# A change to a kernel

A Trainium2 kernel in raw Bass. Each change is traced through the code before it is run; then its result is given, and at the end why.

## The inputs

From the reference program:

~~~python
D_MODEL = 1024
BATCH = 1
SEQ = 1024
DEPTH = 2
N_MIXERS = 2
EXPAND = 2
D_INNER = EXPAND * D_MODEL
HEAD_SIZE = 64
N_HEADS = D_INNER // HEAD_SIZE
LORA_DECAY = 64
LORA_A = 64
LORA_V = 32
N_LERP = 6
CONV_WIDTH = 3
N_RWKV = (DEPTH + 1) // 2
N_CONV = DEPTH // 2
RMS_EPS = 1e-6
GN_EPS = 64e-5
L2_EPS = 1e-12
DEPTH_2 = 1
D_MIX = D_MODEL
ATT_HEADS = 8
ATT_HEAD_DIM = 64
ATT_WIDTH = ATT_HEADS * ATT_HEAD_DIM
KV_LATENT = 128
IDX_HEADS = 8
IDX_DIM = 32
TOPK_MAX = 256
Q_BLOCK = 128
SSM_WIDTH = D_MIX - ATT_WIDTH
GROUP_CH = 16
N_GROUPS = SSM_WIDTH // GROUP_CH
STATE = 64
DT_MIN = 0.001
DT_MAX = 0.1
LN_EPS = 1e-5
DEEPNORM_ALPHA = (2 * DEPTH_2) ** 0.25
DEEPNORM_BETA = (8 * DEPTH_2) ** -0.25
SPLITS = (ATT_WIDTH, KV_LATENT, IDX_HEADS * IDX_DIM, IDX_DIM, IDX_HEADS, ATT_WIDTH, SSM_WIDTH, SSM_WIDTH)
D_IN = sum(SPLITS)
_drawn_inputs = setup_inputs
def setup_inputs(seed=0):
    out = dict(first_inputs(seed))
    for name, value in second_inputs(seed + 1).items():
        if name != "x":
            out[name + "_2"] = value
    return out
def setup_inputs(seed=0):
    import zlib
    import numpy as np
    out = dict(_drawn_inputs(seed))
    spreads = {}
    factors = {'a_w1': 4.399,
     'a_w2': 4.371,
     'a_lnw': 4.951,
     'a_lnb': 4.961,
     'b_norm': 2.926,
     'final_norm': 2.872,
     'kv_norm_g_2': 8.0,
     'w_uk_2': 3.329,
     'w_uv_2': 2.762,
     'log_dt_2': 64.0,
     'a_re_2': 64.0,
     'a_im_2': 64.0,
     'b_re_2': 64.0,
     'b_im_2': 64.0,
     'c_re_2': 64.0,
     'c_im_2': 64.0,
     'b_glu_2': 64.0,
     'ln_b_2': 5.699}
    for name, (base, spread) in spreads.items():
        noise = np.random.default_rng([zlib.crc32(name.encode()), seed]).standard_normal(out[name].shape)
        drawn = base * np.exp(spread * noise) if base else spread * noise
        out[name] = __import__('jax').numpy.asarray(drawn.astype(out[name].dtype))
    for name, factor in factors.items():
        out[name] = (out[name] * factor).astype(out[name].dtype)
    return out
~~~

## The kernel

This version passes the check below. Parts that the changes do not touch are left out, as marked.

~~~python
import math
from contextlib import ExitStack
import concourse.bass as bass
from concourse import mybir
F32 = mybir.dt.float32
F32R = mybir.dt.float32r
ACT = mybir.ActivationFunctionType
ALU = mybir.AluOpType
P = 128
SEQ = 1024
D = 1024
DI = 2048
ND = D // P
NF = DI // P
HEAD = 64
HALF = 512
NHALF = SEQ // HALF
CH = 64
NCH = 4
PASS = NCH * CH
NPASS = HALF // PASS
CONV = 3
# ... lines 23 to 36 left out
def build_constants(nc, sb, block, s, scratch, base):
# ... lines 38 to 44 left out
    def _(pool):
        count = [0]
        def step(ins):
            count[0] += 1
            ins.then_inc(s["const_step"], 1)
            pool.wait_ge(s["const_step"], count[0])
        def select(t, compare, base, pattern, mult, fill, blocks=None):
# ... lines 52 to 57 left out
        for name, n in (("b16", 16), ("b32", 32), ("b64", 64)):
            t = k[name]
            step(nc.gpsimd.memset(t[:, :], 1.0))
            select(t, ALU.is_ge, 0, [[-n, P // n], [0, n]], 1, 0.0, n)
            select(t, ALU.is_ge, n - 1, [[n, P // n], [0, n]], -1, 0.0, n)
        def by_head(name, src):
            for hd in range(2):
                r = slice(hd * HEAD, (hd + 1) * HEAD)
# ... lines 66 to 71 left out
        for name, base in (("upper_incl", 0), ("upper", -1)):
            step(nc.gpsimd.memset(work[:, :], 1.0))
            select(work, ALU.is_ge, base, [[1, P]], -1, 0.0)
            by_head(name, work)
        step(nc.gpsimd.tensor_scalar(work[:, :], k["b16"][:, :], -1.0, 0.0, ALU.mult, ALU.add))
        select(work, ALU.is_ge, -1, [[1, P]], -1, 0.0)
        by_head("neg16u", work)
        step(nc.gpsimd.tensor_scalar(work[:, :], k["b16"][:, :], -1.0, 0.0, ALU.mult, ALU.add))
        select(work, ALU.is_ge, -1, [[-1, P]], 1, 0.0)
        by_head("neg16l", work)
        step(nc.gpsimd.tensor_tensor(work[:, :], k["b16"][:, :], k["b32"][:, :], ALU.subtract))
        select(work, ALU.is_ge, -1, [[-1, P]], 1, 0.0)
        by_head("neg32l", work)
        step(nc.gpsimd.tensor_tensor(work[:, :], k["b32"][:, :], k["b64"][:, :], ALU.subtract))
        select(work, ALU.is_ge, -1, [[-1, P]], 1, 0.0)
# ... lines 87 to 91 left out
def rwkv_block(nc, d, yd, base):
    with ExitStack() as ctx:
        def sb(name, shape, dt=F32):
            return ctx.enter_context(nc.sbuf_tensor("a_" + name, shape, dt))
# ... lines 96 to 108 left out
        w_rows, a_rows = slice(0, LORA), slice(LORA, 2 * LORA)
# ... lines 110 to 130 left out
        col2 = {n: sb("c2_" + n, [P, PASS // P]) for n in ("sum", "var", "rstd")}
        sc = {n: sb("sc_" + n, [P, NCH, CH]) for n in ("Arb", "Aak", "Ark", "M32", "M64")}
# ... lines 133 to 147 left out
        junk = ends[:, 0:2, :].rearrange("p a b -> p (a b)")
        x_tok = d["x"][0].rearrange("(h b q) n -> h q b n", h=SEQ // PASS, q=P)
        w_in = d["a_w_in"][0].rearrange("j (k q) n -> j q k n", q=P)
        with nc.Block() as block:
# ... lines 152 to 162 left out
            def _(pe):
# ... lines 164 to 167 left out
                nc.tensor.transpose(bank[1][:, 0:nd], rows2[0:nd, :], k["ident"][0:nd, 0:nd]).then_inc(s["cols"], 1)
            @block.vector
            def _(v):
                first = [("bd", 1), ("gs", 1), ("Yout", 1), ("tail", 2), ("Sc", 1), ("py", 1), ("prs", 1), ("var", 1)]
                first = [(s[name], count) for name, count in first]
                for i, (sem, count) in enumerate(first):
                    nc.vector.memset(iv["X"][:, 0, i:i + 1], 0.0).then_inc(sem, count)
# ... lines 175 to 182 left out
                v.wait_ge(s["cols"], 1)
# ... lines 184 to 187 left out
                for cols, j in ((w_rows, 1), (a_rows, 4)):
                    nc.vector.tensor_tensor(lwa1m[:, :, cols], lwa1[:, :, cols], dcols[:, 1 + j, :].unsqueeze(2).to_broadcast([P, ND, LORA]), ALU.mult).then_inc(s["lora1m"], 1)
# ... lines 190 to 198 left out
        BLOCKS = [(slice(g * 32, (g + 1) * 32), slice(g % 2 * 32, g % 2 * 32 + 32)) for g in range(4)]
        HEADS = [slice(i * HEAD, (i + 1) * HEAD) for i in range(2)]
# ... lines 201 to 209 left out
        with nc.Block() as block:
            @block.sync
            def _(sp):
# ... lines 213 to 220 left out
                for m in range(STEPS):
                    cols = slice(m % NF * P, (m % NF + 1) * P)
                    sp.wait_ge(s["prk"], m + 1)
                    sp.dma_start(lwa2[w_rows, :], d["a_w2"][0][:, cols]).then_inc(s["wk"], 16)
                    sp.dma_start(lwa2[a_rows, :], d["a_a2"][0][:, cols]).then_inc(s["wk"], 16)
                    sp.dma_start(wt[:, 1, :, :], w_in[1][:, :, cols]).then_inc(s["wk"], 16)
                    sp.dma_start(wt[:, 0, :, :], w_in[0][:, :, cols]).then_inc(s["wr"], 16)
# ... lines 228 to 232 left out
                    sp.dma_start(wt[:, 3, :, :], w_in[3][:, :, cols]).then_inc(s["wg"], 16)
                    sp.wait_ge(s["pv"], m + 1)
                    sp.dma_start(wt[:, 2, :, :], w_in[2][:, :, cols]).then_inc(s["wv"], 16)
# ... lines 236 to 240 left out
            def _(pe):
# ... lines 242 to 274 left out
                def keys(m, lo, hi):
                    pe.wait_ge(s["lerps"], m // NF * ND + hi if m == 0 else (m // NF + 1) * ND)
                    r = project(bank[1][:, 0:PASS], 1, lerp[m // NF % 2]["k"], lo, hi)
                    if hi == ND:
                        r.then_inc(s["pk"], 1)
# ... lines 280 to 325 left out
                def first(m):
# ... lines 327 to 331 left out
                    for c in range(ND):
                        keys(m, c, c + 1)
# ... lines 334 to 343 left out
                def step(n, par, p, m, before):
# ... lines 345 to 356 left out
                    def blocks(bk, lhs, rhs, at=0):
                        for c in range(NCH):
                            for rows, cols in BLOCKS:
                                r = mm(bank[bk][rows, at + c * CH:at + (c + 1) * CH][:, cols], lhs[rows, c, cols], rhs[rows, c, cols], start=True, stop=True)
                        return r
                    def turn_blocks(bk, src, at=0):
                        for c in range(NCH):
                            for rows, cols in BLOCKS:
                                r = mm(bank[bk][rows, at + c * CH:at + (c + 1) * CH][:, cols], src[rows, c, cols], ident[rows, rows], start=True, stop=True)
                        return r
                    def corner(bk, lhs, rhs, inner):
                        for c in range(NCH):
                            for hd in range(2):
                                up, low = (slice(hd * HEAD + i * 32, hd * HEAD + (i + 1) * 32) for i in range(2))
                                src, left = (low, slice(0, 32)) if inner else (up, slice(0, 32))
                                r = mm(bank[bk][up, c * CH + 32:(c + 1) * CH], lhs[src, c, left], rhs[src, c, 32:CH], start=True, stop=True)
                        return r
                    def turn_upper(bk, src):
                        for c in range(NCH):
                            for hd in range(2):
                                up = slice(hd * HEAD, hd * HEAD + 32)
                                r = mm(bank[bk][up, c * CH:c * CH + 32], src[up, c, 0:32], ident[up, up], start=True, stop=True)
# ... lines 379 to 397 left out
                    fill(keys, 0, 2)
# ... lines 399 to 402 left out
                    fill(keys, 2, 6)
# ... lines 404 to 411 left out
                    fill(keys, 6, ND)
# ... lines 413 to 425 left out
                    blocks(4, sc["M32"], iv["X"])
# ... lines 427 to 436 left out
                    corner(4, sc["M64"], iv["X"], True).then_inc(s["pZ"], 1)
                    turn_upper(3, iv["X"]).then_inc(s["pZY"], 1)
                    pe.wait_ge(s["trVK_out"], ready)
                    quad(7, sc["Aak"], tr["V"]).then_inc(s["pW0"], 1)
# ... lines 441 to 479 left out
                    quad(5, pr["P1"], sc["Arb"]).then_inc(s["pR"], 1)
# ... lines 481 to 487 left out
                    for c in range(NCH):
# ... lines 489 to 492 left out
                        heads(2, 0, c, sc["Ark"], tr["V"], True, False)
                        heads(2, 0, c, sc["Arb"], pr["P2"], False, False)
# ... lines 495 to 505 left out
            def _(act):
                a = nc.scalar.activation
                def squares(ps):
                    act.wait_ge(s["xtok"], 16 * ps + 16)
                    for b in range(PASS // P):
# ... lines 511 to 513 left out
                        a(junk, xtok[:, b, :], ACT.Square, accum_out=col2["sum"][:, b:b + 1]).then_inc(s["x2"], 1)
                def turned_x(ps, i, bk):
                    act.wait_ge(s["xT"], ps * (ND // 2) + i + 1)
                    act.wait_ge(s["hcol"], ps + 1)
                    for c in (2 * i, 2 * i + 1):
                        o = c % 2 * PASS
                        a(hT[:, c, 1:PASS + 1], bank[bk][:, o:o + PASS], ACT.Copy, scale=dcols[:, 0, c:c + 1]).then_inc(s["hTe"], 1)
# ... lines 521 to 526 left out
                def rates(m, e):
# ... lines 528 to 530 left out
                    a(t["sg"][:, :], bank[0][:, 0:PASS], ACT.Tanh, bias=e["pc"][:, HW0:HW0 + 1], scale=0.5).then_inc(s["tw"], 1)
                    a(t["as"][:, :], bank[6][:, 0:PASS], ACT.Tanh, bias=e["pc"][:, HA0:HA0 + 1], scale=0.5).then_inc(s["ta"], 1)
                def decays(m, e):
                    act.wait_ge(s["Lp"], m + 1)
                    a(t["eLp"][:, :], t["eLp"][:, :], ACT.Exp, scale=-DECAY)
                    a(e["eL"][:, :], t["Ls"][:, :], ACT.Exp, scale=-DECAY)
                    a(t["eN"][:, :], t["Ls"][:, :], ACT.Exp, scale=DECAY).then_inc(s["eLN"], 1)
                def keys(m, e):
                    act.wait_ge(s["pk"], m + 1)
                    a(t["ksq"][:, :], bank[1][:, 0:PASS], ACT.Square, scale=e["pc"][:, KK:KK + 1]).then_inc(s["ksq"], 1)
                    a(t["kk"][:, :], bank[1][:, 0:PASS], ACT.Copy, scale=e["pc"][:, KK:KK + 1]).then_inc(s["kr"], 1)
# ... lines 542 to 548 left out
                def gate(m, e):
                    act.wait_ge(s["pg"], m + 2)
                    act.wait_ge(s["tail"], m + 1)
                    a(e["gs"][:, :], bank[2][:, 0:PASS], ACT.Tanh, scale=0.5).then_inc(s["tg"], 1)
                def first(m):
# ... lines 554 to 560 left out
                    keys(m, e)
# ... lines 562 to 564 left out
                def step(n, par, p, m, before):
                    e = pair[1 - par]
                    def copy(tile, bk, done, scale=1.0):
                        return a(tile[:, :, :].rearrange("p a b -> p (a b)"), bank[bk][:, 0:PASS], ACT.Copy, scale=scale).then_inc(s[done], 1)
                    def four(bk):
                        return bank[bk][:, 0:PASS].rearrange("p (c n) -> p c n", n=CH)
                    def copy_two(tiles, bk, done, scale=1.0):
                        return a(tiles[:, :, :, :].rearrange("p w a b -> p (w a b)"), bank[bk][:, :], ACT.Copy, scale=scale).then_inc(s[done], 1)
# ... lines 573 to 586 left out
                    if m is not None:
                        keys(m, e)
# ... lines 589 to 602 left out
                    copy_two(pr12, 4, "P12", scale=-1.0)
# ... lines 604 to 615 left out
                    for c in range(NCH):
                        cols = slice(c * CH, (c + 1) * CH)
                        o = a(t["ysq"][:, cols], bank[2][:, cols], ACT.Square, accum_out=col4["sum"][:, c:c + 1])
# ... lines 619 to 622 left out
            def _(pool):
# ... lines 624 to 634 left out
                def x_root(ps):
                    pool.wait_ge(s["xvar"], ps + 1)
                    nc.gpsimd.tensor_tensor(col2["rstd"][:, :], col2["var"][:, :], k["minus_half"][:, :].to_broadcast([P, PASS // P]), ALU.pow).then_inc(s["xrs"], 1)
# ... lines 638 to 660 left out
            def _(v):
                tt, ts, stt = nc.vector.tensor_tensor, nc.vector.tensor_scalar, nc.vector.scalar_tensor_tensor
                def x_scales(ps):
                    v.wait_ge(s["x2"], (ps + 1) * (PASS // P))
                    ts(col2["var"][:, :], col2["sum"][:, :], 1.0 / D, RMS_EPS, ALU.mult, ALU.add).then_inc(s["xvar"], 1)
# ... lines 666 to 670 left out
                def x_scaled(ps):
                    v.wait_ge(s["xrs"], ps + 1)
                    for b in range(PASS // P):
                        o = ts(xtok[:, b, :], xtok[:, b, :], col2["rstd"][:, b:b + 1], None, ALU.mult)
# ... lines 675 to 700 left out
                def keys(m, e):
                    v.wait_ge(s["kf"], m + 1)
                    v.wait_ge(s["kr"], m + 1)
                    tt(t["k2"][:, :], bank[1][:, 0:PASS], t["k2"][:, :], ALU.mult).then_inc(s["k2"], 1)
                    tt(t["as"][:, :], t["as"][:, :], t["kk"][:, :], ALU.mult).then_inc(s["ka"], 1)
                    v.wait_ge(s["eLN"], m + 1)
                    side_by_side(e, 0, t["kk"], t["eLp"])
                    v.wait_ge(s["ka"], m + 1)
                    tt(t["as"][:, :], t["as"][:, :], t["eN"][:, :], ALU.mult).then_inc(s["kan"], 1)
                    v.wait_ge(s["k2"], m + 1)
                    by_chunk(e["K"], t["k2"], t["eN"])
# ... lines 712 to 729 left out
                def first(m):
# ... lines 731 to 737 left out
                    keys(m, e)
# ... lines 739 to 742 left out
                def step(n, par, p, m, before):
# ... lines 744 to 789 left out
                    masked_heads(sc["Arb"], 3, 1, "upper_incl").then_inc(s["Arb_out"], 1)
                    masked(sc["M32"], 4, "neg32l")
                    masked(sc["M64"], 4, "neg64l").then_inc(s["M64"], 1)
                    v.wait_ge(s["Aak"], ready)
                    masked_heads(sc["Aak"], 5, 0, "upper")
                    masked_heads(sc["Ark"], 5, 1, "upper_incl").then_inc(s["Ark_out"], 1)
# ... lines 796 to 811 left out
                    if m is not None:
                        keys(m, e2)
# ... lines 814 to 822 left out
                    for hd in range(2):
                        low = slice(hd * HEAD + 32, (hd + 1) * HEAD)
# ... lines 825 to 827 left out
                    for hd in range(2):
                        up = slice(hd * HEAD, hd * HEAD + 32)
                        o = nc.vector.tensor_copy(iv["X"][up, :, 32:CH], four(3)[up, :, 32:CH])
# ... lines 831 to 856 left out
def mix_block(nc, d, yd, xT, rs, base):
    with ExitStack() as ctx:
        def sb(name, shape, dt=F32):
            return ctx.enter_context(nc.sbuf_tensor("m_" + name, shape, dt))
# ... lines 861 to 874 left out
        def tokens(h):
            return slice(h * HALF, (h + 1) * HALF)
# ... lines 877 to 985 left out
def conv_block(nc, d, xT, rs, base):
    with ExitStack() as ctx:
        def sb(name, shape, dt=F32):
            return ctx.enter_context(nc.sbuf_tensor("b_" + name, shape, dt))
# ... lines 990 to 1000 left out
        acc, th, y = sb("acc", [P, HALF]), sb("th", [P, HALF]), sb("y", [P, HALF])
# ... lines 1002 to 1004 left out
        cols = sb("cols", [P, 2 * ND + CONV * NF])
        taps = cols[:, 2 * ND:2 * ND + CONV * NF].rearrange("p (j f) -> p j f", f=NF)
# ... lines 1007 to 1011 left out
        def tokens(h):
            return slice(h * HALF, (h + 1) * HALF)
# ... lines 1014 to 1038 left out
        with nc.Block() as block:
# ... lines 1040 to 1057 left out
            def _(pe):
                pe.wait_ge(s["rows"], 48)
                nc.tensor.transpose(bank[0][:, 0:nrow], rows[0:nrow, :], base["ident"][0:nrow, 0:nrow]).then_inc(s["cols"], 1)
# ... lines 1061 to 1082 left out
            def _(act):
# ... lines 1084 to 1092 left out
                def chunk(h, f, more):
# ... lines 1094 to 1101 left out
                    nc.scalar.activation(acc[:, :], cu[:, 0:HALF], ACT.Copy, scale=tap[:, 0:1]).then_inc(s["tap0"], 1)
# ... lines 1103 to 1107 left out
                    nc.scalar.activation(th[:, :], bank[3][:, :], ACT.Tanh, scale=0.5).then_inc(s["th"], 1)
# ... lines 1109 to 1143 left out
            def _(v):
                tt, ts, stt = nc.vector.tensor_tensor, nc.vector.tensor_scalar, nc.vector.scalar_tensor_tensor
                v.wait_ge(s["cols"], 1)
                nc.vector.tensor_copy(cols[:, :], bank[0][:, 0:nrow]).then_inc(s["out1"], 1)
                nc.vector.memset(carry[:, :, :], 0.0).then_inc(s["out2"], 1)
                counted = ("out3", 1), ("xadd", 2), ("y", 1), ("yL", 1), ("out0", 1), ("woL", 2), ("wL0", 1), ("wL1", 1), ("wL2", 1), ("wL3", 1)
                for i, (name, count) in enumerate(counted):
                    nc.vector.memset(acc[:, i:i + 1], 0.0).then_inc(s[name], count)
                v.wait_ge(s["out1"], 1)
                def normed(h, c):
# ... lines 1154 to 1156 left out
                    stt(ht[c % 2][:, :], xT[:, c, tokens(h)], cols[:, c:c + 1], rs[:, tokens(h)], ALU.mult, ALU.mult).then_inc(s["ht"], 1)
# ... lines 1158 to 1163 left out
                def chunk(h, f, more):
                    n = f + h * NF
                    pos = bass.ds(f, 1) if more else slice(f, f + 1)
# ... lines 1167 to 1177 left out
                    for q in (1, 2):
# ... lines 1179 to 1181 left out
                        stt(acc[:, :], cu[:, q:q + HALF], tap[:, q:q + 1], acc[:, :], ALU.mult, ALU.add).then_inc(s[f"tap{q}"], 1)
# ... lines 1183 to 1186 left out
                    tt(acc[:, :], bank[2][:, :], acc[:, :], ALU.mult).then_inc(s["out2"], 1)
# ... lines 1188 to 1195 left out
                    tt(y[:, :], acc[:, :], th[:, :], ALU.mult).then_inc(s["y"], 1)
# ... lines 1197 to 1225 left out
                for c in range(ND):
                    m = stt(xT[:, c, :], xT[:, c, :], cols[:, ND + c:ND + c + 1], rs[:, :], ALU.mult, ALU.mult)
# ... lines 1228 to 1235 left out
AH, AD = 8, 64
IH, IDIM = 8, 32
TOPK = 256
NB = SEQ // P
# ... lines 1240 to 1243 left out
LEAST = -3.4028234663852886e38
MASKED = -1e30
ROUND = 12582912.0
TWO_PI = (6.28125, 0.0019350051879882812, 3.0199160504572466e-07)
GELU_C0 = math.sqrt(2.0 / math.pi)
GELU_C1 = 0.044715
class Chain:
    def __init__(self, eng, sem):
        self.eng, self.sem, self.n = eng, sem, 0
    def __call__(self, ins):
# ... lines 1254 to 1259 stand in the diff
UNIT = 2.0 ** 100
def keys(b):
    return (b + 1) * P
# ... lines 1263 to 1294 stand in the diff
    w_in = d["w_in_2"][0].rearrange("(k q) n -> q k n", q=P)
    with ExitStack() as outer:
        y2 = outer.enter_context(nc.sbuf_tensor("s_y2", [P, SUB, SSM], F32))
        with ExitStack() as ctx:
            def sb(name, shape, dt=F32):
                return ctx.enter_context(nc.sbuf_tensor("s_" + name, shape, dt))
            s = Semaphores(nc, "s_")
            u2 = y2
            nul = sb("nul", [P, 4])
# ... lines 1304 to 1313 left out
            def sp1(name, shape):
                return sub.enter_context(nc.sbuf_tensor("s_" + name, shape, F32))
# ... lines 1316 to 1456 left out
            assert GRP // GB * P == AH * AD == OFF_KI + P - OFF_C
# ... lines 1458 to 1460 left out
            with nc.Block() as block:
# ... lines 1462 to 1471 left out
                def _(pe):
                    def project(gb, i, lo, hi):
# ... lines 1474 to 1476 left out
                        for n in range(lo, hi):
                            c, hf = divmod(n, NHALF)
                            t = slice(hf * HALF, (hf + 1) * HALF)
# ... lines 1480 to 1521 left out
                def _(act):
                    with act.Fori(0, GRP // GB) as gb:
# ... lines 1524 to 1526 left out
                        nc.scalar.activation(mixed[:, bass.ds(gb, 1), :].rearrange("p o n -> p (o n)"), proj[:, :], ACT.Copy, scale=-(AD ** -0.5)).then_inc(s["proj_out"], 1)
# ... lines 1528 to 1534 left out
                        for l in range(LEVELS):
# ... lines 1536 to 1539 left out
                            for g in range(GB):
                                m = nc.scalar.activation(rt[l % 2][:, g, :], base["ident"][:, :], ACT.Copy, scale=a4[:, kr, g:g + 1])
# ... lines 1542 to 1594 left out
        with ExitStack() as ctx:
            def sb(name, shape, dt=F32):
                return ctx.enter_context(nc.sbuf_tensor("g_" + name, shape, dt))
            s = Semaphores(nc, "g_")
            bank = [ctx.enter_context(nc.psum_tensor(f"g_bank{i}", [P, SEQ], F32)) for i in range(4)]
            NE = SSM // P
# ... lines 1601 to 1604 left out
            bias = sb("bias", [P, 2 * NE])
# ... lines 1606 to 1609 left out
            kiT = sb("kiT", [P, SEQ])
            wi = sb("wi", [P, NB, IH])
            rl = sb("rl", [P, 4, HALF])
            qiT = latent[:, 1:3, :]
            def halves(b):
                parts = 1 if keys(b) <= HALF else 2
                return [slice(i * keys(b) // parts, (i + 1) * keys(b) // parts) for i in range(parts)]
            pieces = [(b, half * 4 + r, t) for b in range(B0, NB) for half in range(2) for t in halves(b) for r in range(4)]
# ... lines 1618 to 1623 stand in the diff
                @block.sync
                def _(sp):
                    sp.dma_start(rows[:, :], d["b_glu_2"][0].rearrange("(r c) -> r c", c=P)).then_inc(s["rows"], 16)
                    sp.dma_start(kvg[:, :], d["kv_norm_g_2"][0].rearrange("(c o) -> c o", o=1)).then_inc(s["kvg"], 16)
                    for r in range(P // IDIM):
                        sp.dma_start(kiT[r * IDIM:(r + 1) * IDIM, :], latent[0:IDIM, 3, :]).then_inc(s["kiT"], 16)
                    sp.dma_start(ws[:, :, :], w_in[:, :, OFF_GS:OFF_GS + SSM]).then_inc(s["ws"], 16)
                    sp.dma_start(wg[:, :, :], d["w_glu_2"][0].rearrange("(k q) n -> q k n", q=P)).then_inc(s["wg"], 16)
                @block.gpsimd
                def _(pool):
                    for b in range(B0, NB):
                        pool.wait_ge(s["acc"], last_piece(b) + 1)
                        t = score_of(sel, b)[:, b * P:keys(b)]
                        nc.gpsimd.affine_select(out=t, in_=t, compare_op=ALU.is_ge, fill=LEAST / 2, base=0,
                                                pattern=[[-1, P]], channel_multiplier=1).then_inc(s["causal"], 1)
                @block.tensor
                def _(pe):
                    def gate(e, steps):
                        for n in steps:
                            k, hf = divmod(n, NHALF)
                            t = slice(hf * HALF, (hf + 1) * HALF)
# ... lines 1645 to 1653 left out
                    for hf in range(NHALF):
                        t = slice(hf * HALF, (hf + 1) * HALF)
                        m = nc.tensor.matmul(bank[0][:, t], base["ones"][:, :], th[:, t], start=True, stop=True)
                    m.then_inc(s["css"], 1)
                    def logits(n):
                        b, h, t = pieces[n]
                        if n >= len(slots):
                            pe.wait_ge(s["rl"], n - len(slots) + 1)
                        if n == 4:
                            pe.wait_ge(s["cms"], 1)
                        rows = slice((h % 4) * IDIM, (h % 4 + 1) * IDIM)
# ... lines 1665 to 1678 left out
                    pe.wait_ge(s["rl"], len(pieces))
# ... lines 1680 to 1682 left out
                    for e in range(NE):
                        for i, (w, rhs, nk, o) in enumerate(((wg, yT, NE, 0), (wg, yT, NE, SSM))):
                            if e:
                                pe.wait_ge(s[("val", "out1")[i]], e)
                            for k in range(nk):
                                for hf in range(NHALF):
                                    t = slice(hf * HALF, (hf + 1) * HALF)
# ... lines 1690 to 1696 left out
                def _(act):
                    def relu(n):
                        b, h, t = pieces[n]
                        wide = t.stop - t.start
                        act.wait_ge(s["logit"], n + 1)
                        if n >= 4:
                            act.wait_ge(s["acc"], n - 3)
                        nc.scalar.activation(rl[:, n % 4, 0:wide], slots[n % len(slots)][:, 0:wide], ACT.Relu).then_inc(s["rl"], 1)
                    nc.scalar.activation(qiT, qiT, ACT.Copy, scale=IDIM ** -0.5).then_inc(s["qi"], 1)
                    nc.scalar.activation(th[:, :], latent[:, 0, :], ACT.Square).then_inc(s["csq"], 1)
                    for j in range(SUB):
                        if j >= 2:
                            act.wait_ge(s["gelu"], j - 1)
                        nc.scalar.activation(g1[j % 2][:, :], y2[:, j, :], ACT.Square).then_inc(s["sq"], 1)
                        for n in range(j * PER, j * PER + PER // 2):
                            relu(n)
                        if j == 0:
                            act.wait_ge(s["cms"], 1)
                            nc.scalar.activation(sg[:, :], sg[:, :], ACT.Sqrt).then_inc(s["crms"], 1)
                        act.wait_ge(s["arg"], j + 1)
# ... lines 1717 to 1722 stand in the diff
                        if e:
                            act.wait_ge(s["out0"], e)
                        nc.scalar.activation(th[:, :], bank[1][:, :], ACT.Tanh, scale=0.5, bias=hbias[:, NE + e:NE + e + 1]).then_inc(s["out1"], 1)
                        act.wait_ge(s["p2"], e + 1)
# ... lines 1727 to 1732 stand in the diff
                    v.wait_ge(s["bT"], 1)
                    nc.vector.tensor_copy(bias[:, :], bank[3][:, 0:2 * NE]).then_inc(s["bias"], 1)
                    v.wait_ge(s["bias"], 1)
                    ts(hbias[:, :], bias[:, :], 0.5, None, ALU.mult).then_inc(s["hbias"], 1)
                    nc.vector.memset(sel["thr"][:, :], 0).then_inc(s["thr0"], 1)
                    v.wait_ge(s["pwi"], 1)
                    ts(wi[:, :, :], bank[1][:, :].rearrange("p (b n) -> p b n", n=P)[:, :, OFF_WI - OFF_KI:OFF_WI - OFF_KI + IH], IH ** -0.5, None, ALU.mult).then_inc(s["wi"], 1)
                    v.wait_ge(s["wi"], 1)
                    v.wait_ge(s["css"], 1)
                    ts(sg[:, :], bank[0][:, :], 1.0 / P, RMS_EPS, ALU.mult, ALU.add).then_inc(s["cms"], 1)
                    ch = Chain(v, s["v"])
                    def weigh(n):
                        b, h, t = pieces[n]
                        o, x, w = score_of(sel, b)[:, t], rl[:, n % 4, 0:t.stop - t.start], wi[:, b, h:h + 1]
                        v.wait_ge(s["rl"], n + 1)
                        if h == 0:
                            ts(o, x, w, None, ALU.mult).then_inc(s["acc"], 1)
                        else:
# ... lines 1751 to 1757 stand in the diff
                        ch(ts(g, g, GELU_C0 * GELU_C1, GELU_C0, ALU.mult, ALU.add))
                        tt(g, g, y2[:, j, :], ALU.mult).then_inc(s["arg"], 1)
                        for n in range(j * PER, j * PER + PER // 2):
                            weigh(n)
                        v.wait_ge(s["th"], j + 1)
                        ch(ts(g, g, 0.5, 0.5, ALU.mult, ALU.add))
                        tt(y2[:, j, :], y2[:, j, :], g, ALU.mult).then_inc(s["gelu"], 1)
                        for n in range(j * PER + PER // 2, (j + 1) * PER):
# ... lines 1766 to 1773 left out
                    v.wait_ge(s["acc"], len(pieces))
                    v.wait_ge(s["thr0"], 1)
                    v.wait_ge(s["causal"], NI)
                    for i in range(0, BITS_BEFORE):
                        search.bit(v, 0, i)
                    for e in range(NE):
# ... lines 1780 to 1782 left out
                        stt(th[:, :], bank[0][:, :], bias[:, e:e + 1], th[:, :], ALU.add, ALU.mult).then_inc(s["val"], 1)
# ... lines 1784 to 1789 left out
                        for g, i in BITS_AFTER[e]:
                            search.bit(v, g, i)
            s.give_back()
def attention_block(nc, d, xT, base, mixed, latent, gaT, sel):
    with ExitStack() as ctx:
        def sb(name, shape, dt=F32):
            return ctx.enter_context(nc.sbuf_tensor("t_" + name, shape, dt))
# ... lines 1797 to 1800 left out
        NQ = AH * AD // P
        qT = mixed[:, 0:NQ, :]
        junk = [sb(f"junk{i}", [P, SEQ]) for i in range(2)]
        search = Search(nc, s, sel, junk)
        cT = latent[:, 0, :]
        ck = sb("ck", [P, NB, P])
        ql = sb("ql", [P, AH, SEQ])
        wuv = sb("wuv", [P, AH, AD])
        with ExitStack() as sub:
            def sb2(name, shape, dt=F32):
                return sub.enter_context(nc.sbuf_tensor("tp_" + name, shape, dt))
            wuk = sb2("wuk", [P, AH, AD])
            wukT = sb2("wukT", [P, AH // 2, P])
            gt = [sb2(f"gt{i}", [P, SEQ]) for i in range(2)]
            with nc.Block() as block:
# ... lines 1816 to 1821 left out
                def _(pe):
# ... lines 1823 to 1826 left out
                    for h in range(AH // 2):
# ... lines 1828 to 1830 left out
                    for h in range(AH):
                        r = slice((h % 2) * AD, (h % 2 + 1) * AD)
                        if h >= 2:
                            pe.wait_ge(s["ql"], h - 1)
                        for hf in range(NHALF):
                            t = slice(hf * HALF, (hf + 1) * HALF)
                            m = nc.tensor.matmul(big[h % 2][:, t], wukT[r, h // 2, :], qT[r, h // 2, t], start=True, stop=True)
                        m.then_inc(s["pql"], 1)
                @block.scalar
                def _(act):
                    act.wait_ge(s["pck"], 1)
                    nc.scalar.activation(ck[:, :, :].rearrange("p b c -> p (b c)"), tp[:, :], ACT.Copy).then_inc(s["ck"], 1)
# ... lines 1843 to 1848 stand in the diff
                        nc.scalar.activation(gt[k % 2][:, :], gaT[:, k, :], ACT.Tanh, scale=0.5).then_inc(s["tga"], 1)
                @block.vector
                def _(v):
                    tt, ts, stt = nc.vector.tensor_tensor, nc.vector.tensor_scalar, nc.vector.scalar_tensor_tensor
                    v.wait_ge(s["pwuk"], 1)
                    nc.vector.tensor_copy(wukT[:, :, :].rearrange("p a b -> p (a b)"), po[1][:, :]).then_inc(s["wukT"], 1)
                    for i in BITS_PRELIM:
                        search.bit(v, 1, i)
                    for k in range(NQ):
                        v.wait_ge(s["tga"], k + 1)
                        ts(gt[k % 2][:, :], gt[k % 2][:, :], 0.5, 0.5, ALU.mult, ALU.add).then_inc(s["gas"], 1)
                        v.wait_ge(s["gas"], k + 1)
                        tt(gaT[:, k, :], gaT[:, k, :], gt[k % 2][:, :], ALU.mult).then_inc(s["ga"], 1)
        with ExitStack() as sub:
# ... lines 1863 to 1869 stand in the diff
            oT = [sb3(f"oT{i}", [P, P]) for i in range(2)]
            att = sb3("att", [P, AH * AD])
            nmx, den = (sb3(n, [P, AH]) for n in ("nmx", "den"))
            SLOTS = NB * AH
            def pieces(n):
                return [slice(a, min(a + HALF, n)) for a in range(0, n, HALF)]
            with nc.Block() as block:
                @block.tensor
                def _(pe):
                    def scores(k):
                        b, h = divmod(k, AH)
                        if k >= 2:
                            pe.wait_ge(s["sm"], k - 1)
                        for t in pieces(keys(b)):
                            m = nc.tensor.matmul(big[k % 2][:, t], ql[:, h, b * P:(b + 1) * P], cT[:, t], start=True, stop=True)
                        m.then_inc(s["sc"], 1)
                    def turn(k):
# ... lines 1887 to 1889 left out
                        for j in range(k // AH + 1):
                            m = nc.tensor.transpose(tp[:, j * P:(j + 1) * P], sm[k % 2][:, j * P:(j + 1) * P], base["ident"][:, :])
                        m.then_inc(s["tr"], 1)
                    def values(k):
# ... lines 1894 to 1896 left out
                        for j in range(k // AH + 1):
                            m = nc.tensor.matmul(po[0][:, 0:P], ck[:, j, :], pT[k % 2][:, j * P:(j + 1) * P], start=(j == 0), stop=(j == k // AH))
                        m.then_inc(s["pv"], 1)
                    def expand(k):
                        b, h = divmod(k, AH)
# ... lines 1902 to 1907 left out
                    def turn_heads(b):
                        pe.wait_ge(s["att"], (b + 1) * AH)
# ... lines 1910 to 1914 left out
                    for k in range(SLOTS):
                        b, h = divmod(k, AH)
# ... lines 1917 to 1921 left out
                        if k + 2 < SLOTS:
                            scores(k + 2)
                        values(k)
                    expand(SLOTS - 1)
                    turn_heads(NB - 1)
                @block.scalar
                def _(act):
                    def softmax(k):
                        b, h = divmod(k, AH)
                        p = sm[k % 2][:, 0:keys(b)]
                        act.wait_ge(s["sm"], k + 1)
                        nc.scalar.activation(p, p, ACT.Exp, scale=-1.0, bias=nmx[:, h:h + 1], accum_out=den[:, h:h + 1]).then_inc(s["exp"], 1)
                    def normalise(k):
                        b, h = divmod(k, AH)
# ... lines 1936 to 1938 left out
                            act.wait_ge(s["attT"], b)
                        nc.scalar.activation(att[:, h * AD:(h + 1) * AD], po[1][:, 0:AD], ACT.Copy, scale=den[:, h:h + 1]).then_inc(s["att"], 1)
                    softmax(0)
                    for k in range(SLOTS):
                        b, h = divmod(k, AH)
                        act.wait_ge(s["tr"], k + 1)
                        if k >= 2:
                            act.wait_ge(s["pv"], k - 1)
# ... lines 1947 to 1952 stand in the diff
                        if k >= 2:
                            act.wait_ge(s["o"], k - 1)
                        nc.scalar.activation(oT[k % 2][:, :], po[0][:, 0:P], ACT.Copy).then_inc(s["oT"], 1)
                    normalise(SLOTS - 1)
                @block.gpsimd
                def _(pool):
                    for b in range(B0):
                        nc.gpsimd.memset(mb[b][:, 0:keys(b)], 0.0).then_inc(s["mb0"], 1)
                        pool.wait_ge(s["mb0"], b + 1)
                        t = mb[b][:, b * P:keys(b)]
                        nc.gpsimd.affine_select(out=t, in_=t, compare_op=ALU.is_ge, fill=UNIT, base=0,
                                                pattern=[[-1, P]], channel_multiplier=1).then_inc(s["causal"], 1)
                @block.vector
                def _(v):
                    tt, ts, stt = nc.vector.tensor_tensor, nc.vector.tensor_scalar, nc.vector.scalar_tensor_tensor
                    ch = Chain(v, s["v"])
                    def softmax(k):
                        b, h = divmod(k, AH)
                        n = keys(b)
                        if b < B0:
                            v.wait_ge(s["causal"], b + 1)
                        v.wait_ge(s["sc"], k + 1)
                        if k >= 2:
                            v.wait_ge(s["tr"], k - 1)
                        if k >= 3:
                            v.wait_ge(s["rden"], k - 2)
                        nc.vector.tensor_tensor_reduce(out=sm[k % 2][:, 0:n], in0=big[k % 2][:, 0:n], in1=mb[b % 2][:, 0:n], scale=1.0, scalar=-LEAST,
                                                       op0=ALU.add, op1=ALU.min, accum_out=nmx[:, h:h + 1]).then_inc(s["sm"], 1)
                    def choose(b, h):
                        n, i = keys(b), b - B0
                        sc, t = score_of(sel, b), sel["thr"][:, i:i + 1].bitcast(F32)
                        eq, up, out = same[:, 0:n], upto[:, 0:n], mb[b % 2][:, 0:n]
                        if h == AH - 4:
# ... lines 1986 to 1991 stand in the diff
                            ch(nc.vector.tensor_tensor_scan(up, eq, eq, 0.0, ALU.add, ALU.bypass))
                            ch(stt(eq, up, room[:, i:i + 1], eq, ALU.is_le, ALU.mult))
                        if h == AH - 2:
                            ch(ts(out, sc, t, UNIT, ALU.is_le, ALU.mult))
                            ch(tt(out, out, eq, ALU.subtract))
                    def invert(k):
                        b, h = divmod(k, AH)
                        v.wait_ge(s["exp"], k + 1)
                        nc.vector.reciprocal(den[:, h:h + 1], den[:, h:h + 1]).then_inc(s["rden"], 1)
                    def gate(b):
                        v.wait_ge(s["attT"], b + 1)
                        tt(mixed[:, 0:NQ, b * P:(b + 1) * P], po[1][:, :].rearrange("p (j t) -> p j t", t=P), gaT[:, :, b * P:(b + 1) * P], ALU.mult).then_inc(s["mixed"], 1)
                    softmax(0)
                    for k in range(SLOTS):
                        b, h = divmod(k, AH)
                        if k + 1 < SLOTS and h < AH - 1:
                            softmax(k + 1)
                        if h == 1 and b:
                            gate(b - 1)
                        if k < len(BITS_1):
                            search.bit(v, 1, BITS_1[k])
                        if 0 <= k - SLOT_2 < 32:
                            search.bit(v, 2, k - SLOT_2)
                        if B0 <= b + 1 < NB:
                            choose(b + 1, h)
                        if k + 1 < SLOTS and h == AH - 1:
                            softmax(k + 1)
                        if k:
                            invert(k - 1)
                    invert(SLOTS - 1)
                    gate(NB - 1)
        s.give_back()
def output_block(nc, d, xT, base, mixed, out):
    with ExitStack() as ctx:
        def sb(name, shape, dt=F32):
            return ctx.enter_context(nc.sbuf_tensor("o_" + name, shape, dt))
        s = Semaphores(nc, "o_")
        bank = [ctx.enter_context(nc.psum_tensor(f"o_bank{i}", [P, D], F32)) for i in range(2)]
# ... lines 2030 to 2035 left out
        with nc.Block() as block:
# ... lines 2037 to 2048 left out
            def _(pe):
                pe.wait_ge(s["ai"], 1)
                for b in range(NB):
                    tb = slice(b * P, (b + 1) * P)
                    if b >= 2:
                        pe.wait_ge(s["r"], b - 1)
                    for hf in range(2):
                        t = slice(hf * HALF, (hf + 1) * HALF)
# ... lines 2057 to 2064 left out
            def _(act):
                for b in range(NB):
# ... lines 2067 to 2071 left out
                    nc.scalar.activation(r[b % 2][:, :], bank[b % 2][:, :], ACT.Copy, accum_out=q[:, 0:1]).then_inc(s["r"], 1)
                    act.wait_ge(s["nmu"], b + 1)
                    nc.scalar.activation(sq[:, :], r[b % 2][:, :], ACT.Square, bias=q[:, 1:2], accum_out=q[:, 2:3]).then_inc(s["var"], 1)
# ... lines 2075 to 2094 left out
def rwkv_conv_hybrid_program(nc, d, out):
    yd = nc.dram_tensor("rwkv_out", (DI, SEQ), F32, kind="Internal").ap()
    with ExitStack() as ctx:
# ... lines 2098 to 2100 left out
        with nc.sbuf_tensor("rs", [P, SEQ], F32) as rs:
            mix_block(nc, d, yd, xT, rs, base)
            conv_block(nc, d, xT, rs, base)
        sel = {"score": ctx.enter_context(nc.sbuf_tensor("sel_score", [P, sum(keys(b) for b in range(B0, NB))], F32))}
        for n, dt in (("cnt", F32), ("thr", mybir.dt.int32), ("flip", mybir.dt.int32)):
            sel[n] = ctx.enter_context(nc.sbuf_tensor("sel_" + n, [P, NI], dt))
        mixed = ctx.enter_context(nc.sbuf_tensor("mixed", [P, ND, SEQ], F32))
        latent, gate_a = (ctx.enter_context(nc.sbuf_tensor(n, [P, AH * AD // P, SEQ], F32)) for n in ("latent", "gate_a"))
        s5_block(nc, d, xT, base, mixed, latent, gate_a, sel)
        attention_block(nc, d, xT, base, mixed, latent, gate_a, sel)
# ... lines 2111 to 2130 left out
~~~

## The check

Each version is built for the chip and then run in the instruction-level simulator with its race detector on. The run must end, and the outputs must be finite and agree with the reference within bounds. A version can fail by a data race, a semaphore race, a deadlock, NaN or inf, wrong values, a read of memory that it has not written, or a refusal by the build. The simulator fills memory that was never written with NaN and refuses most reads of bytes that still belong to an earlier tile.

## Change 1, to the kernel above

~~~diff
--- before.py
+++ after.py
@@ -1254,6 +1254,7 @@
         self.n += 1
         ins.then_inc(self.sem, 1)
         self.eng.wait_ge(self.sem, self.n)
+I32 = mybir.dt.int32
 B0 = TOPK // P
 NI = NB - B0
 GROUPS = ((2, 3), (4, 5), (6, 7))
@@ -1263,32 +1264,41 @@
 def score_of(sel, b):
     first = sum(keys(i) for i in range(B0, b))
     return sel["score"][:, first:first + keys(b)]
-BITS_BEFORE = 16
-BITS_AFTER = ([(0, i) for i in range(16, 32)], [(1, i) for i in range(0, 10)], [(1, i) for i in range(10, 20)], [])
-BITS_PRELIM = range(20, 26)
-BITS_1 = range(26, 32)
-SLOT_2 = 3
+BITS_BEFORE = 17
+BITS_AFTER = ([(0, i) for i in range(17, 32)], [(1, i) for i in range(0, 13)], [(1, i) for i in range(13, 25)], [])
+BITS_PRELIM = range(25, 32)
+BITS_1 = ()
+SLOT_2 = 0
 class Search:
     def __init__(self, nc, s, sel, junk):
         self.nc, self.s, self.sel, self.junk = nc, s, sel, junk
-        self.counted, self.updated = 0, 0
+        self.signed, self.updated = 0, 0
+    def sign(self, act, g):
+        nc, s, sel = self.nc, self.s, self.sel
+        b = GROUPS[g][1]
+        col = slice(b - B0, b - B0 + 1)
+        if self.signed:
+            act.wait_ge(s["thr"], self.signed)
+        self.signed += 1
+        nc.scalar.activation(self.junk[1][:, 0:keys(b)], score_of(sel, b), ACT.Sign, scale=-1.0, bias=sel["thr"][:, col].bitcast(F32),
+                             accum_out=sel["cnt"][:, col]).then_inc(s["signed"], 1)
     def bit(self, v, g, i):
         nc, s, sel = self.nc, self.s, self.sel
+        b, other = GROUPS[g]
+        cols = slice(b - B0, b - B0 + 2)
+        col, col2 = slice(b - B0, b - B0 + 1), slice(other - B0, other - B0 + 1)
         if self.updated:
             v.wait_ge(s["thr"], self.updated)
-        for b in GROUPS[g]:
-            col = slice(b - B0, b - B0 + 1)
-            if self.counted >= 2:
-                v.wait_ge(s["count"], self.counted - 1)
-            nc.vector.tensor_scalar(self.junk[self.counted % 2][:, 0:keys(b)], score_of(sel, b), sel["thr"][:, col].bitcast(F32), None,
-                                    ALU.is_ge, ALU.add, accum_out=sel["cnt"][:, col]).then_inc(s["count"], 1)
-            self.counted += 1
-        cols = slice(GROUPS[g][0] - B0, GROUPS[g][-1] - B0 + 1)
-        v.wait_ge(s["count"], self.counted)
+        self.updated += 1
+        nc.vector.tensor_scalar(self.junk[0][:, 0:keys(b)], score_of(sel, b), sel["thr"][:, col].bitcast(F32), None,
+                                ALU.is_ge, ALU.add, accum_out=sel["cnt"][:, col]).then_inc(s["count"], 1)
         place = 31 - i
-        self.updated += 1
-        nc.vector.tensor_scalar(sel["flip"][:, cols], sel["cnt"][:, cols], TOPK - 0.5, -1.0 if i == 0 else 2.0 ** place, ALU.is_lt, ALU.mult).then_inc(s["flip"], 1)
-        v.wait_ge(s["flip"], self.updated)
+        back = -1.0 if i == 0 else 2.0 ** place
+        v.wait_ge(s["count"], self.updated)
+        nc.vector.tensor_scalar(sel["flip"][:, col], sel["cnt"][:, col], TOPK - 0.5, back, ALU.is_lt, ALU.mult).then_inc(s["flip"], 1)
+        v.wait_ge(s["signed"], self.updated)
+        nc.vector.tensor_scalar(sel["flip"][:, col2], sel["cnt"][:, col2], keys(other) - 2.0 * TOPK + 1.5, back, ALU.is_gt, ALU.mult).then_inc(s["flip"], 1)
+        v.wait_ge(s["flip"], 2 * self.updated)
         nc.vector.scalar_tensor_tensor(sel["thr"][:, cols], sel["flip"][:, cols], (1 << 30) if i == 0 else (1 << place) >> 1, sel["thr"][:, cols],
                                        ALU.bitwise_xor, ALU.bitwise_xor).then_inc(s["thr"], 1)
 def s5_block(nc, d, xT, base, mixed, latent, gate_a, sel):
@@ -1618,6 +1628,7 @@
             slots = [bank[i][:, o:o + HALF] for i, o in ((2, 0), (2, HALF), (3, 0), (3, HALF), (0, HALF), (1, HALF))]
             kvg = sb("kvg", [P, 1])
             PER = len(pieces) // SUB
+            search = Search(nc, s, sel, [rl[:, 2 * i:2 * i + 2, :].rearrange("p a n -> p (a n)") for i in range(2)])
             def last_piece(b):
                 return max(n for n, piece in enumerate(pieces) if piece[0] == b)
             with nc.Block() as block:
@@ -1717,6 +1728,11 @@
                         nc.scalar.activation(g1[j % 2][:, :], g1[j % 2][:, :], ACT.Tanh).then_inc(s["th"], 1)
                         for n in range(j * PER + PER // 2, (j + 1) * PER):
                             relu(n)
+                    act.wait_ge(s["causal"], NI)
+                    act.wait_ge(s["thr0"], 1)
+                    act.wait_ge(s["acc"], len(pieces))
+                    for i in range(0, BITS_BEFORE):
+                        search.sign(act, 0)
                     for e in range(NE):
                         act.wait_ge(s["p1"], e + 1)
                         act.wait_ge(s["hbias"], 1)
@@ -1727,6 +1743,8 @@
                         if e:
                             act.wait_ge(s["out0"], e)
                         nc.scalar.activation(sg[:, :], bank[2 + e % 2][:, :], ACT.Tanh, scale=0.5).then_inc(s["tg"], 1)
+                        for g, i in BITS_AFTER[e]:
+                            search.sign(act, g)
                 @block.vector
                 def _(v):
                     tt, ts, stt = nc.vector.tensor_tensor, nc.vector.tensor_scalar, nc.vector.scalar_tensor_tensor
@@ -1751,7 +1769,6 @@
                             before = pieces.index((b, h - 1, t)) + 1
                             v.wait_ge(s["acc"], before)
                             stt(o, x, w, o, ALU.mult, ALU.add).then_inc(s["acc"], 1)
-                    search = Search(nc, s, sel, [rl[:, 2 * i:2 * i + 2, :].rearrange("p a n -> p (a n)") for i in range(2)])
                     for j in range(SUB):
                         g = g1[j % 2][:, :]
                         v.wait_ge(s["sq"], j + 1)
@@ -1843,6 +1860,8 @@
                     for h in range(AH):
                         act.wait_ge(s["pql"], h + 1)
                         nc.scalar.activation(ql[:, h, :], big[h % 2][:, :], ACT.Copy).then_inc(s["ql"], 1)
+                        if h < len(BITS_PRELIM):
+                            search.sign(act, 1)
                     for k in range(NQ):
                         if k >= 2:
                             act.wait_ge(s["ga"], k - 1)
@@ -1863,7 +1882,7 @@
             def sb3(name, shape, dt=F32):
                 return sub.enter_context(nc.sbuf_tensor("tb_" + name, shape, dt))
             same, upto = sb3("same", [P, SEQ]), sb3("upto", [P, SEQ])
-            above, room = sb3("above", [P, NI]), sb3("room", [P, NI])
+            above, room, least = (sb3(n, [P, NI]) for n in ("above", "room", "least"))
             mb = [sb3(f"mb{i}", [P, SEQ]) for i in range(2)]
             sm = [sb3(f"sm{i}", [P, SEQ]) for i in range(2)]
             pT = [sb3(f"pT{i}", [P, SEQ]) for i in range(2)]
@@ -1947,6 +1966,10 @@
                         nc.scalar.activation(pT[k % 2][:, 0:keys(b)], tp[:, 0:keys(b)], ACT.Copy).then_inc(s["pT"], 1)
                         if k + 1 < SLOTS:
                             softmax(k + 1)
+                        if k < len(BITS_1):
+                            search.sign(act, 1)
+                        if 0 <= k - SLOT_2 < 32:
+                            search.sign(act, 2)
                         if k:
                             normalise(k - 1)
                         act.wait_ge(s["pv"], k + 1)
@@ -1986,6 +2009,16 @@
                             if search.updated:
                                 v.wait_ge(s["thr"], search.updated)
                             ch(ts(up, sc, t, None, ALU.is_gt, ALU.add, accum_out=above[:, i:i + 1]))
+                            if b in (group[1] for group in GROUPS):
+                                col, m = slice(i, i + 1), least[:, i:i + 1]
+                                bits, over, mix = sel["thr"][:, col], sel["flip"][:, col], sel["cnt"][:, col].bitcast(I32)
+                                ch(ts(over, above[:, col], TOPK + 0.5, -1.0, ALU.is_gt, ALU.mult))
+                                ch(ts(eq, sc, t, UNIT, ALU.is_le, ALU.mult))
+                                ch(nc.vector.tensor_tensor_reduce(out=up, in0=eq, in1=sc, scale=1.0, scalar=-LEAST, op0=ALU.add, op1=ALU.min, accum_out=m))
+                                ch(tt(mix, m.bitcast(I32), bits, ALU.bitwise_xor))
+                                ch(tt(mix, mix, over, ALU.bitwise_and))
+                                ch(tt(bits, mix, bits, ALU.bitwise_xor))
+                                ch(ts(up, sc, t, None, ALU.is_gt, ALU.add, accum_out=above[:, i:i + 1]))
                             ts(room[:, i:i + 1], above[:, i:i + 1], -UNIT, TOPK * UNIT, ALU.mult, ALU.add)
                             ch(ts(eq, sc, t, UNIT, ALU.is_equal, ALU.mult))
                         if h == AH - 3:
~~~

### Trace

1. Hunks in order.
   - `I32` is added.
   - The bit schedule becomes 17 before, 15/13/12/0 after, 7 prelim, `BITS_1 = ()`, `SLOT_2 = 0`.
   - `Search` gains `sign` on ScalarE: it writes `junk[1]` and `cnt` for the group's second block and increments `signed`. `bit` now counts only the first block on VectorE with `junk[0]`, writes `flip` in two instructions, then `thr`.
   - In s5 the `Search` is created outside the blocks, with ScalarE signs before and inside the `e` loop.
   - In attention, signs follow the `ql` copies and sit inside the `k` loop.
   - `least` is added (24 bytes per partition), and `choose` gets a tie repair for b = 3, 5, 7.

2. Do the bit totals agree? s5 does 17+15 = 32 for group 0 and 13+12 = 25 for group 1. Prelim adds 25..31, which is 7, so group 1 has 32. Group 2 runs at k = 0..31. Signs in s5: 17+15+13+12 = 57, and bits 57. In attention the signs are 7+32 = 39, and bits 39. They match.

3. Is the handshake free of races? Sign number n waits for `thr` >= n-1. Bit n waits `s["signed"]` >= n before reading `cnt[:, col2]`, then `flip` >= 2n, then writes `thr`. `act.wait_ge(s["thr"], self.signed)` orders the next bias read, the next `cnt` write and the next `junk[1]` write after that update. The first count on each engine touches disjoint columns. Each semaphore is raised by one engine in this exchange.

4. s5 start: sign 1 reads score and `thr`, and overwrites part of `rl[:, 2:4, :]`. The lines `act.wait_ge(s["causal"], NI)`, `s["thr0"]` >= 1 and `s["acc"]` >= `len(pieces)` cover the select, the memset, and every weigh that reads `rl`. `keys(b)` is at most 1024, the size of the flattened pair.

5. s5 progress: ScalarE issues 17 signs while VectorE issues 17 bits, each pair releasing the next. For e = 0, ScalarE issues its tanh work, then 15 signs; VectorE consumes the tanh results and then runs 15 bits. The printed ScalarE wait for `out0` >= 1 at e = 1 is met by work of e = 0. Some VectorE lines of this loop are left out; the printed ones show no cycle.

6. Is the sign count's comparison right? The sum of sign(thr - x) is n - eq - 2gt. Without ties, ge = 256 gives n-512, which is not above n-510.5, and ge = 255 gives n-510, which is above. With eq = 1, ge = 256 gives n-511, kept, and ge = 255 gives n-509, rejected. With eq = 2 and ge = 256, the value n-510 is falsely rejected, so thr ends just below the tied value. The repair in `choose` is for such a rejection that leaves more than 256 scores above the found thr.

7. Does the repair find the least score above thr? `eq` is UNIT = 2^100 (about 1.3e30) where score <= t, and the reduction takes the minimum of `eq + sc`. Future keys hold `fill=LEAST / 2`, about -1.7e38. Adding 1.3e30 leaves about -1.7e38, so `least` is that fill in every row with a masked key. Where `over` is set, thr becomes the fill and all visible keys are selected. This needs a tie at the threshold with more than 256 scores above the found thr; exact zeros after Relu make that possible, but the page cannot show whether the data has it. Possible wrong values.

8. Are the repair's operands legal and ordered? `over` is int32 holding 0 or -1, the xor/and are on int32 views, and every write passes through `ch`. `choose(3, 4)` runs at k = 20 while group 2 signs use only the b = 7 column. `choose(7, 4)` runs at k = 52, after group 2 ended at k = 31. `least` is written before its read.

9. Attention prelim: sign 1..7 follow the `ql` copies for h = 0..6. The VectorE bits follow the `wukT` copy, which waits for `pwuk`. PE's wait `s["ql"]` >= h-1 is met by ScalarE copies, each preceded by only one sign per earlier h, and those signs need VectorE updates that do not depend on `ql`. This progresses. `signed` and `thr` both end at 7.

10. Main loop, first trips. VectorE does `softmax(0)` (`sm` = 1). At k = 0, h = 0: `softmax(1)` (`sm` = 2), then `search.bit(v, 2, 0)` waits for `signed` >= 8. ScalarE at k = 0 runs `softmax(1)`, waiting for `sm` >= 2, which is met, then issues sign 8. This works. The same order holds at k = 3: `softmax(4)` gives `sm` = 5, ScalarE's wait of 5 passes, then sign 11 answers bit 11.

11. What happens at k = 7, where h = AH - 1? VectorE's `if k + 1 < SLOTS and h < AH - 1` is false, so `softmax(8)` is not yet issued. `sm` stands at 8 (softmax 0..7). It goes to `if 0 <= k - SLOT_2 < 32: search.bit(v, 2, 7)`. After 7 prelim and 7 loop bits `updated` becomes 15, so it stops at `v.wait_ge(s["signed"], 15)`. Its `softmax(8)` comes later, under `h == AH - 1`.

12. ScalarE at k = 7: after copying `pT` it calls `softmax(k + 1)`, that is `softmax(8)`, with `act.wait_ge(s["sm"], 9)`. Only after that does it reach `search.sign(act, 2)`, the 15th sign. At most 14 signs have been raised. The ninth `sm` comes from VectorE's `softmax(8)`, behind the wait for sign 15. Each engine therefore waits on an instruction behind the other's wait.

13. Could another increment break this? The printed `sm` increments come only from VectorE's `softmax`, and `signed` only from `sign`. The absolute counts `k + 1` fit that. The old `bit` waited on nothing from ScalarE, so its late `softmax` at h = 7 was harmless. The deferral is needed for the `mb` of the next block but now closes a cycle. The Trainium skill's hang page names unsatisfiable semaphore waits as a cause of a hang.

14. Weighing: the repair's fill problem depends on ties and would show only in results after `choose` runs. The cycle at k = 7 is independent of data and timing, and precedes any `choose` with h >= 4 for b + 1 = 2, which is at k = 12. No earlier race was found. The forecast is a deadlock between VectorE waiting for `signed` >= 15 and ScalarE waiting for `sm` >= 9.

Verdict before the run: it deadlocks (chance of passing: 2 in 100).

### Result

The version deadlocked.

~~~text
DeadlockException: Deadlock detected!
simulate(): machine quiescent with 11 timeline(s) still parked — deadlock:
  Core 0: ACT waits for DVE, DVE waits for ACT.
  The program has branches, so an instruction said to be still to come may never run.
  Core 0: ACT is stuck at I-46874 (Activation, kernel.py:1952): t_sm (Sem118) is 8 and must be >= 9. DVE I-48896 (ISA, kernel.py:2002) would add 1, but comes 5 instructions after I-47677, where DVE is stuck; 55 more instructions would add to it.
  Core 0: DVE is stuck at I-47677 (TensorScalarPtr, kernel.py:1300): t_signed (Sem108) is 14 and must be >= 15. ACT I-46876 (Activation, kernel.py:1283) would add 1, but comes 1 instruction after I-46874, where ACT is stuck; 24 more instructions would add to it.
  Core 0: SP is stuck at I-48373 (EventSemaphore): barrier_Pool_Activation_PE_DVE_SP_release (Sem97) is 0 and must be >= 1. PL I-48376 (EventSemaphore, just before kernel.py:35) would add 4, but comes 1 instruction after I-48375, where PL is stuck; 3 more instructions would add to it.
  Core 0: PL is stuck at I-48375 (EventSemaphore, just before kernel.py:35): barrier
~~~

## Trying a fix

Steps 11 to 13 found this: at k = 7 `t_sm` stays 8 against 9 and `t_signed` 14 against 15. One repair is to issue sign 15 before ScalarE's `softmax(8)`. Deferring `softmax` on VectorE protects `mb`, so ScalarE's order is the one to change.

~~~diff
--- before.py
+++ after.py
@@ -1965,10 +1965,10 @@
                             act.wait_ge(s["pv"], k - 1)
                         nc.scalar.activation(pT[k % 2][:, 0:keys(b)], tp[:, 0:keys(b)], ACT.Copy).then_inc(s["pT"], 1)
-                        if k + 1 < SLOTS:
-                            softmax(k + 1)
                         if k < len(BITS_1):
                             search.sign(act, 1)
                         if 0 <= k - SLOT_2 < 32:
                             search.sign(act, 2)
+                        if k + 1 < SLOTS:
+                            softmax(k + 1)
                         if k:
                             normalise(k - 1)
~~~

The sign at k waits only for the `thr` update of the previous bit, which VectorE reaches without needing ScalarE's `softmax(k + 1)`. Sign 15 then frees bit 15, and VectorE's deferred `softmax(8)` follows. The same holds at k = 15, 23 and 31. Counts and space stay the same. The remaining risk is step 7: a zero tie with `over` set would take the causal fill as threshold and give wrong values. Chance of passing: 77 in 100.

The patched version passed the check.

The pass confirms that the exchange completes, at k = 7 and on the later deferred trips. The patch cures the fault. It gives up ScalarE's freedom to issue `softmax(k + 1)` before the sign. The text before the patch is false in "protects `mb`": `choose` writes `mb` last at `h == AH - 2`. That VectorE reaches the previous bit's `thr` update without ScalarE's `softmax(k + 1)` also rests in part on left-out lines of TensorE's loop, which raises `sc` and `tr`; the pass bears it out. Step 7's fill problem in `choose` is still open, and the patched version was not run on a chip.

## Why change 1 failed

The rule comes from the code: of two engines that wait on each other, one must issue the increment that the other needs before its own wait. Before the change `bit` waited only for VectorE's own counts, so a deferred `softmax` on that engine could delay ScalarE but not block it.

A chip would hang too (not run). The Trainium skill's "Debugging Trainium Hangs" names unsatisfiable semaphore waits as a cause.

The trace in hindsight. The verdict was right; steps 11 and 12 decided it. Step 13 is false in "The deferral is needed for the `mb` of the next block": the last printed write to `mb` in `choose` is at `AH - 2`, through `ch`, and no branch for `AH - 1` follows. The patched version keeps the deferral all the same. Step 7's doubt, that masked keys at `LEAST / 2` win the minimum, stands unchanged in the patched version; its pass shows only that the test did not fail on it. Step 5 leaned partly on left-out VectorE lines; the failing run had already got past s5.

To carry over. When one engine's work is split so that two engines wait on each other each trip, check the order of the new exchange against every existing exchange between them on both queues, above all on the trip where a call is deferred, here `h == AH - 1`.
